# Key-cache re-layout cut to some head pairs, spatial-weight preparation split into loads and compute, and head pair 0's gate projected directly

A Trainium2 kernel in Tile, reviewed for correctness before it was run.

## The reference

~~~python
import jax, jax.numpy as jnp
from jax import lax
import numpy as np
D_MODEL = 1024
BATCH = 1
SEQ = 512
DEPTH = 2
DEC_BATCH = 8
DEC_SEQ = 16
PAST_LEN = 256
CHUNK = 64
N_MIXERS = 2
N_GMLP = (DEPTH + 1) // 2
N_FOX = DEPTH // 2
EXPAND = 2
D_BRANCH = EXPAND * D_MODEL
GMLP_BLOCK = 128
GMLP_GROUPS = 16
GMLP_GROUP_DIM = D_BRANCH // GMLP_GROUPS
FOX_HEADS = 16
FOX_HEAD_DIM = D_BRANCH // FOX_HEADS
Q_BLOCK = 128
PLE_DIM = 256
FORGET_BIAS_INIT = 4.0
RMS_EPS = 1e-6
LN_EPS = 1e-5
kernel_name = "hybrid_gmlp_fox_streaming_step"
def rms_norm(x, g):
    xf = x.astype(jnp.float32)
    y = xf * lax.rsqrt(jnp.mean(xf * xf, axis=-1, keepdims=True) + RMS_EPS)
    return (y * g.astype(jnp.float32)).astype(x.dtype)
def layer_norm(x, g, b):
    xf = x.astype(jnp.float32)
    mu = jnp.mean(xf, axis=-1, keepdims=True)
    var = jnp.mean(jnp.square(xf - mu), axis=-1, keepdims=True)
    y = (xf - mu) * lax.rsqrt(var + LN_EPS) * g.astype(jnp.float32) + b.astype(jnp.float32)
    return y.astype(x.dtype)
def chunk_causal_mask(n):
    i = jnp.arange(n)
    return (i[None, :] // CHUNK) <= (i[:, None] // CHUNK)
def gmlp_branch(h, w_in, ln_g, ln_b, w_s, b_s, w_out):
    B, T, _ = h.shape
    E = D_BRANCH
    proj = h @ w_in
    uv = jax.nn.gelu(proj[..., :2 * E])
    z = proj[..., 2 * E:]
    u = uv[..., :E]
    v = layer_norm(uv[..., E:], ln_g, ln_b)
    n = min(T, GMLP_BLOCK)
    nb = T // n
    wm = jnp.where(chunk_causal_mask(n)[None], w_s[:, :n, :n], 0.0).astype(v.dtype)
    vb = v.reshape(B, nb, n, GMLP_GROUPS, GMLP_GROUP_DIM)
    s = jnp.einsum('gij,bnjgc->bnigc', wm, vb) + b_s[:, :n].T[None, None, :, :, None].astype(v.dtype)
    y = u * s.reshape(B, T, E) * jax.nn.silu(z)
    return y @ w_out, v
def fox_project(h, w_in, b_f):
    B, T, _ = h.shape
    E = D_BRANCH
    proj = h @ w_in
    shp = (B, T, FOX_HEADS, FOX_HEAD_DIM)
    q = proj[..., :E].reshape(shp)
    k = proj[..., E:2 * E].reshape(shp)
    v = proj[..., 2 * E:3 * E].reshape(shp)
    z = proj[..., 3 * E:4 * E]
    logf = jax.nn.log_sigmoid(proj[..., 4 * E:].astype(jnp.float32) + b_f.astype(jnp.float32))
    return q, k, v, z, logf
def fox_attend_prompt(q, k, v, logf):
    B, S, H, dh = q.shape
    scale = dh ** -0.5
    cT = jnp.cumsum(logf, axis=1).transpose(0, 2, 1)
    nq = S // Q_BLOCK
    qb = q.reshape(B, nq, Q_BLOCK, H, dh).transpose(1, 0, 2, 3, 4)
    cqb = cT.reshape(B, H, nq, Q_BLOCK).transpose(2, 0, 1, 3)
    key_pos = jnp.arange(S)
    def block(args):
        qi, ci, start = args
        s = jnp.einsum('bqhd,bkhd->bhqk', qi, k).astype(jnp.float32) * scale
        s = s + ci[..., :, None] - cT[:, :, None, :]
        qpos = start + jnp.arange(Q_BLOCK)
        s = jnp.where(key_pos[None, :] <= qpos[:, None], s, -jnp.inf)
        p = jax.nn.softmax(s, axis=-1).astype(v.dtype)
        return jnp.einsum('bhqk,bkhd->bqhd', p, v)
    o = lax.map(block, (qb, cqb, jnp.arange(nq, dtype=jnp.int32) * Q_BLOCK))
    return o.transpose(1, 0, 2, 3, 4).reshape(B, S, H * dh)
def fox_attend_sample(q, k_new, v_new, logf_new, k_cache, v_cache, logf_cache):
    B, T, H, dh = q.shape
    P = k_cache.shape[1]
    scale = dh ** -0.5
    k = jnp.concatenate([k_cache.astype(k_new.dtype), k_new], axis=1)
    v = jnp.concatenate([v_cache.astype(v_new.dtype), v_new], axis=1)
    cT = jnp.cumsum(jnp.concatenate([logf_cache.astype(jnp.float32), logf_new], axis=1), axis=1).transpose(0, 2, 1)
    s = jnp.einsum('bqhd,bkhd->bhqk', q, k).astype(jnp.float32) * scale
    s = s + cT[:, :, P:, None] - cT[:, :, None, :]
    mask = jnp.arange(P + T)[None, :] <= (P + jnp.arange(T))[:, None]
    s = jnp.where(mask, s, -jnp.inf)
    p = jax.nn.softmax(s, axis=-1).astype(v.dtype)
    return jnp.einsum('bhqk,bkhd->bqhd', p, v).reshape(B, T, H * dh)
def setup_inputs(seed: int = 0) -> dict:
    key = jax.random.key(seed)
    ks = jax.random.split(key, 20)
    f32 = jnp.float32
    E = D_BRANCH
    def nrm(k, shape, scale=1.0):
        return jax.random.normal(k, shape, f32) * scale
    return {
        "x_prompt": nrm(ks[0], (BATCH, SEQ, D_MODEL)),
        "x_sample": nrm(ks[1], (DEC_BATCH, DEC_SEQ, D_MODEL)),
        "cache_fox_k": nrm(ks[2], (N_FOX, DEC_BATCH, PAST_LEN, FOX_HEADS, FOX_HEAD_DIM)),
        "cache_fox_v": nrm(ks[3], (N_FOX, DEC_BATCH, PAST_LEN, FOX_HEADS, FOX_HEAD_DIM)),
        "cache_fox_logf": jax.nn.log_sigmoid(FORGET_BIAS_INIT + nrm(ks[4], (N_FOX, DEC_BATCH, PAST_LEN, FOX_HEADS))),
        "p_prompt": nrm(ks[5], (DEPTH, BATCH, SEQ, PLE_DIM)),
        "p_sample": nrm(ks[6], (DEPTH, DEC_BATCH, DEC_SEQ, PLE_DIM)),
        "norm_pre": 1.0 + 0.1 * nrm(ks[7], (DEPTH, D_MODEL)),
        "norm_post": 1.0 + 0.1 * nrm(ks[8], (DEPTH, D_MODEL)),
        "gmlp_w_in": nrm(ks[9], (N_GMLP, D_MODEL, 3 * E), D_MODEL ** -0.5),
        "gmlp_ln_g": 1.0 + 0.1 * nrm(ks[10], (N_GMLP, E)),
        "gmlp_ln_b": 0.02 * nrm(ks[11], (N_GMLP, E)),
        "gmlp_w_s": nrm(ks[12], (N_GMLP, GMLP_GROUPS, GMLP_BLOCK, GMLP_BLOCK), GMLP_BLOCK ** -0.5),
        "gmlp_b_s": 1.0 + 0.1 * nrm(ks[13], (N_GMLP, GMLP_GROUPS, GMLP_BLOCK)),
        "gmlp_w_out": nrm(ks[14], (N_GMLP, E, D_MODEL), E ** -0.5),
        "fox_w_in": nrm(ks[15], (N_FOX, D_MODEL, 4 * E + FOX_HEADS), D_MODEL ** -0.5),
        "fox_b_f": FORGET_BIAS_INIT + 0.5 * nrm(ks[16], (N_FOX, FOX_HEADS)),
        "fox_w_out": nrm(ks[17], (N_FOX, E, D_MODEL), E ** -0.5),
        "ple_w_proj": nrm(ks[18], (DEPTH, PLE_DIM, D_MODEL), PLE_DIM ** -0.5),
        "ple_w_gate": nrm(ks[19], (DEPTH, D_MODEL, D_MODEL), D_MODEL ** -0.5),
    }
def reference(x_prompt, x_sample, cache_fox_k, cache_fox_v, cache_fox_logf, p_prompt, p_sample,
              norm_pre, norm_post, gmlp_w_in, gmlp_ln_g, gmlp_ln_b, gmlp_w_s, gmlp_b_s, gmlp_w_out,
              fox_w_in, fox_b_f, fox_w_out, ple_w_proj, ple_w_gate):
    xp, xs = x_prompt, x_sample
    gmlp_v_s = []
    fk_p, fv_p, flf_p = [], [], []
    fk_s, fv_s, flf_s = [], [], []
    for i in range(DEPTH):
        j = i // N_MIXERS
        hp = rms_norm(xp, norm_pre[i])
        hs = rms_norm(xs, norm_pre[i])
        if i % N_MIXERS == 0:
            op, _ = gmlp_branch(hp, gmlp_w_in[j], gmlp_ln_g[j], gmlp_ln_b[j], gmlp_w_s[j], gmlp_b_s[j], gmlp_w_out[j])
            os_, vs = gmlp_branch(hs, gmlp_w_in[j], gmlp_ln_g[j], gmlp_ln_b[j], gmlp_w_s[j], gmlp_b_s[j], gmlp_w_out[j])
            gmlp_v_s.append(vs)
        else:
            qp, kp, vp, zp, lfp = fox_project(hp, fox_w_in[j], fox_b_f[j])
            op = (fox_attend_prompt(qp, kp, vp, lfp) * jax.nn.silu(zp)) @ fox_w_out[j]
            qs, ks_, vs_, zs, lfs = fox_project(hs, fox_w_in[j], fox_b_f[j])
            att_s = fox_attend_sample(qs, ks_, vs_, lfs, cache_fox_k[j], cache_fox_v[j], cache_fox_logf[j])
            os_ = (att_s * jax.nn.silu(zs)) @ fox_w_out[j]
            fk_p.append(kp); fv_p.append(vp); flf_p.append(lfp)
            fk_s.append(ks_); fv_s.append(vs_); flf_s.append(lfs)
        xp = xp + rms_norm(op, norm_post[i])
        xs = xs + rms_norm(os_, norm_post[i])
        xp = xp + jax.nn.sigmoid(xp @ ple_w_gate[i]) * (p_prompt[i] @ ple_w_proj[i])
        xs = xs + jax.nn.sigmoid(xs @ ple_w_gate[i]) * (p_sample[i] @ ple_w_proj[i])
    state_gmlp_v_sample = jnp.stack(gmlp_v_s)
    fox_k_prompt = jnp.stack(fk_p)
    fox_v_prompt = jnp.stack(fv_p)
    fox_logf_prompt = jnp.stack(flf_p)
    fox_k_sample = jnp.stack(fk_s)
    fox_v_sample = jnp.stack(fv_s)
    fox_logf_sample = jnp.stack(flf_s)
    return (xp, xs, state_gmlp_v_sample, fox_k_prompt, fox_v_prompt, fox_logf_prompt, fox_k_sample, fox_v_sample, fox_logf_sample)
_drawn_inputs = setup_inputs
def setup_inputs(seed=0):
    import zlib
    import numpy as np
    out = dict(_drawn_inputs(seed))
    spreads = {}
    factors = {'gmlp_ln_b': 2.926}
    for name, (base, spread) in spreads.items():
        noise = np.random.default_rng([zlib.crc32(name.encode()), seed]).standard_normal(out[name].shape)
        drawn = base * np.exp(spread * noise) if base else spread * noise
        out[name] = __import__('jax').numpy.asarray(drawn.astype(out[name].dtype))
    for name, factor in factors.items():
        out[name] = (out[name] * factor).astype(out[name].dtype)
    return out
~~~

## The kernel before

This version passed the check below.

Parts that the change does not touch are left out, as marked.

~~~python
from contextlib import ExitStack, contextmanager
import numpy as np
import concourse.bass as bass
from concourse import mybir
F32 = mybir.dt.float32
F32R = mybir.dt.float32r
AF = mybir.ActivationFunctionType
ALU = mybir.AluOpType
PSUM = bass.MemoryType.PSUM
DRAM = bass.MemoryType.DRAM
P = 128
D = 1024
E = 2048
H = 16
DH = 128
SEQ = 512
NB = 8
TS = 16
PAST = 256
NT = 5
TOK = NT * P
SA = 384
RMS_EPS = 1e-6
LN_EPS = 1e-5
BIG = 1e30
# ... lines 26 to 28 left out
    i = np.arange(P)
    c[:, C_ID:C_ID + P] = np.eye(P)
    c[:, C_BLK:C_BLK + P] = (i[:, None] // TS) == (i[None, :] // TS)
    c[:, C_CM:C_CM + P] = np.where(i[None, :] <= i[:, None], 0.0, BIG)
    for g in range(2):
        c[:, C_SEL + g * P:C_SEL + (g + 1) * P] = (i[None, :] // TS) == (4 * g + i // 32)[:, None]
    c[:, C_TRI:C_TRI + 512] = np.arange(512)[None, :] >= i[:, None]
    c[:, C_T16:C_T16 + TS] = np.arange(TS)[None, :] >= (i % TS)[:, None]
    c[:, C_M16:C_M16 + TS] = np.where(np.arange(TS)[None, :] <= (i % TS)[:, None], 0.0, BIG)
    return c
def hybrid_trunk(tc, x_prompt, x_sample, ck, cv, clf, p_prompt, p_sample, norm_pre, norm_post,
                 g_win, ln_g, ln_b, w_s, b_s, g_wout, f_win, b_f, f_wout, w_proj, w_gate, consts,
                 y_p, y_s, st_v, fk_p, fv_p, fl_p, fk_s, fv_s, fl_s):
    nc = tc.nc
    NRAW, NW = 3, 5
    N_SMALL = 312
    N_R1 = 17664
    N_WARM = 3
    sbuf = tc.alloc_tile_pool(name="sbuf", bufs=1)
    psum = tc.alloc_tile_pool(name="psum", bufs=1, space=PSUM)
    dram = tc.alloc_tile_pool(name="dram", bufs=1, space=DRAM)
    W = sbuf.tile([P, NW * 2048], F32R, name="W")
    WF = sbuf.tile([P, 256], F32R, name="WF")
    A = sbuf.tile([P, 10240], F32R, name="A")
    RAW = sbuf.tile([P, NRAW * 1024], F32, name="RAW")
    CST = sbuf.tile([P, C_N], F32, name="CST")
    SML = sbuf.tile([P, N_SMALL], F32, name="SML")
    R1 = sbuf.tile([P, N_R1], F32, name="R1")
    def second(name, dt):
        pool = tc.alloc_tile_pool(name=name, bufs=1, reuse_waits="tile")
        return pool, pool.tile([P, 10240], dt, name=name + "_t")
    PB = [psum.tile([P, 512], F32, name=f"pb{i}") for i in range(8)]
    x_sc = dram.tile([NT, P, D], F32, name="x_sc")
    y_sc = dram.tile([H, P, TOK], F32, name="y_sc")
    c_sc = dram.tile([H, SEQ], F32, name="c_sc")
    z_sc = dram.tile([H, P, TOK], F32, name="z_sc")
    kc_sc = dram.tile([16, P, 2048], F32, name="kc_sc")
    cs_sc = dram.tile([P, 272], F32, name="cs_sc")
    rs_sc = dram.tile([16, P], F32, name="rs_sc")
# ... lines 68 to 78 left out
    def small(n=1, keep=False):
        name, first, end = ("kept", 0, 172) if keep else ("small", 172, N_SMALL)
        i = counters.get(name, first)
        if i + n > end:
# ... lines 83 to 85 left out
        return SML[:, i:i + n]
    behind = {}
    def dma(out, in_):
        behind["sp"] = nc.sync.dma_start(out=out, in_=in_)
    @contextmanager
    def queued(*engines):
        with ExitStack() as stack:
            for e in engines:
                stack.enter_context(tc.issue_after(behind[e].ins))
            yield
    units = []
    def u_rows(w, r0, c0, k, n):
        units.append((w[r0:r0 + k * P, c0:c0 + n].rearrange("(k p) n -> p k n", p=P), k))
    for p in range(4):
        for kk in range(4):
            u_rows(g_win[0], kk * 256, E + 512 * p, 2, 512)
    for g in range(0, 16, 2):
        for c0 in (0, 2 * E):
            for kk in range(2):
                u_rows(g_win[0], kk * 512, c0 + g * P, 4, 256)
    def u_tail(wout, layer):
        for h in range(2):
            for kk in range(8):
                u_rows(wout[0], kk * 256, h * 512, 2, 512)
        for h in range(2):
            u_rows(w_proj[layer], 0, h * 512, 2, 512)
        for h in range(2):
            for kk in range(4):
                u_rows(w_gate[layer], kk * 256, h * 512, 2, 512)
    u_tail(g_wout, 0)
    def u_pair(p, parts):
        for part in parts:
            for kk in range(2):
                u_rows(f_win[0], kk * 512, part * E + p * 256, 4, 256)
    u_pair(0, (2, 1))
    Z0 = len(units)
    for p in range(7):
        u_pair(p, (3,))
    Z1 = len(units)
    u_pair(0, (0,))
    for p in range(1, 8):
        u_pair(p, (2, 1, 0) if p < 7 else (2, 1, 0, 3))
    n1 = len(units)
    u_tail(f_wout, 1)
    SEVEN = ((16, 48, 14208), (Z0, Z1, 13504))
    items = []
    raw_slot, raw_last = [], [-1] * (NRAW + 1)
    part_of = {}
    for i in range(len(units)):
        part = next((x for x in SEVEN if x[0] <= i < x[1]), None)
        if part is None:
            items.append((i, None))
        elif i % 2 == part[0] % 2:
            items += [(i, j) for j in range(4)]
            part_of[i] = part
        if part and i == part[0]:
            raw_last[NRAW] = i
        z = min(range(NRAW + (part is not None)), key=lambda z: raw_last[z])
        raw_last[z] = i
        raw_slot.append(RAW[:, z * 1024:z * 1024 + 1024] if z < NRAW else r1(part[2], 1024))
    few = range(Z1, n1 + 12)
    place, last_use = [], [-1] * (2 * NW)
    state = {"raw": 0, "used": 0, "sums": None}
    def raw_of(i):
        return raw_slot[i]
    def fetch(upto):
        while state["raw"] < min(upto, len(units)):
            ap, k = units[state["raw"]]
            dma(raw_of(state["raw"]).rearrange("p (k n) -> p k n", k=k), ap)
            state["raw"] += 1
    def left_operands(i, j):
        (a11, a21), (a12, a22) = ([raw_of(r).rearrange("p (k n) -> p k n", k=4)[:, :, z:z + P] for z in (0, P)] for r in (i, i + 1))
        sf = state["sums"]
        s2, s3, s1, s4 = (sf[:, z * 512:z * 512 + 512].rearrange("p (k n) -> p k n", k=4) for z in range(4))
        if j == 0:
            for o, a, b, op in ((s1, a21, a22, ALU.add), (s2, s1, a11, ALU.subtract), (s3, a11, a21, ALU.subtract),
                                (s4, a12, s2, ALU.subtract)):
                nc.gpsimd.tensor_tensor(out=o, in0=a, in1=b, op=op)
        return (a11, sf[:, :1024], sf[:, 1024:2048], raw_of(i + 1))[j]
    def prefetch(upto, i0=0):
        while len(place) < min(upto, len(items)):
            i = len(place)
            u, j = items[i]
            taken = {z for k in range(i0, i) for z in place[k]}
            step = 1 if j == 0 else 2
            free = [z for z in range(0, 2 * (NW - (u in few)), step) if not taken & set(range(z, z + step))]
            if not free:
                return
            z = min(free, key=lambda z: max(last_use[z:z + step]))
            place.append(range(z, z + step))
            last_use[z:z + step] = [i] * step
            fetch(u + 1 if j is None else u + 2)
            o, n = z * 1024, step * 512
            hi, lo = W[:, o:o + n], W[:, o + n:o + 2 * n]
# ... lines 180 to 248 left out
    SPLITS = ((0, SA), (SA, TOK))
# ... lines 250 to 257 left out
    def run(steps):
        while True:
            try:
                next(steps)
            except StopIteration as e:
                return e.value
    def interleave(steps, pieces):
        now, todo = 0.0, sorted(pieces, key=lambda x: x[0])
        for took in steps:
# ... lines 267 to 271 left out
    pool2, R2 = second("r2a", F32)
    def r2(o, n, p=P):
        return R2[:p, o:o + n]
    def x_dma(eng, t, h):
        eng.dma_start(out=r2(t * D + h * 512, 512), in_=tok_rows(xin_p, xin_s, t)[:, h * 512:(h + 1) * 512])
    grow, ones = r2(7168, D, 1), r2(8192, P, 1)
    warm = r2(8320, 512)
    nc.vector.memset(warm, 0.0)
    nc.vector.memset(ones, 1.0)
# ... lines 281 to 295 left out
    for t in range(NT):
        x, xn = r2(t * D, D), r2(5120 + (t % 2) * D, D)
        ss = [small(), small()]
        nc.scalar.activation(out=xn[:, :512], in_=x[:, :512], func=AF.Square, accum_out=ss[0])
        nc.vector.scalar_tensor_tensor(out=xn[:, 512:], in0=x[:, 512:], scalar=1.0, in1=x[:, 512:], op0=ALU.mult, op1=ALU.mult,
                                       accum_out=ss[1])
        sq = small()
        nc.vector.tensor_tensor(out=sq, in0=ss[0], in1=ss[1], op=ALU.add)
        rs = rstd_of(sq, RMS_EPS)
        for h in range(2):
            hs = slice(h * 512, (h + 1) * 512)
            nc.vector.scalar_tensor_tensor(out=xn[:, hs], in0=x[:, hs], scalar=rs, in1=gb[h], op0=ALU.mult, op1=ALU.mult)
        transposed_split(xn, lambda c: h_hi[:, 4 * c:4 * c + 4, t * P:(t + 1) * P],
                         lambda c: h_lo[:, 4 * c:4 * c + 4, t * P:(t + 1) * P], (5, 6, 7))
        prefetch(t + 1)
    o_ln, o_sum, o_th = 15232, 16256, 17216
    HT = TOK // 2
    pool2.release()
    pool2 = tc.alloc_tile_pool(name="r2t", bufs=1, reuse_waits="tile")
    TB = pool2.tile([P, 7680], F32R, name="tb")
    SF = pool2.tile([P, 2560], F32, name="sf")
    state["sums"] = SF[:, :2048]
    def quarter(i, j):
        return tuple(z[:, 4 * i:4 * i + 4, j * HT:(j + 1) * HT] for z in (h_hi, h_lo))
    def right_sum(i):
        return tuple(TB[:, z:z + 4 * HT].rearrange("p (k n) -> p k n", k=4) for z in (i * 2560, i * 2560 + 1280))
    def right_operands(base, t3, eng):
        b11, b12, b21, b22 = (r1(base + z * 1280, 1280).rearrange("p (k n) -> p k n", k=4) for z in range(4))
        for q, (i, j) in zip((b11, b12, b21, b22), ((0, 0), (0, 1), (1, 0), (1, 1))):
            hi, lo = quarter(i, j)
            eng.tensor_tensor(out=q, in0=f(hi), in1=f(lo), op=ALU.add)
        for o, a, b, dst in ((b11, b12, b11, 0), (b12, b22, b12, t3), (b22, b22, b11, 1), (b21, b21, b22, 2)):
            nc.vector.tensor_tensor(out=o, in0=a, in1=b, op=ALU.subtract)
            if dst is not None:
                split(*right_sum(dst), o)
        return b12
    laid = iter([(p, bg, hh, qd) for p in range(8) for bg in range(2) for hh in range(2) for qd in range(4)])
    def lay_k(n):
        with queued("sp"):
            for _ in range(n):
                p, bg, hh, qd = next(laid)
                d = slice(qd * 32, (qd + 1) * 32)
                dma(kc_sc[2 * p + bg, d, hh * 1024:(hh + 1) * 1024].rearrange("j (n d) -> j n d", d=32),
                    ck[0, 4 * bg:4 * bg + 4, :, 2 * p + hh, d].rearrange("b (c j) d -> j (b c) d", j=32))
    def v_at(p, t):
        return r1(p * 2560 + t * 512, 512)
    lng, lnb = small(16, keep=True), small(16, keep=True)
    def spatial_constants():
        wa = r1(7680, 2048).rearrange("p (g j) -> p g j", g=16)
        gb, sums, rows = r1(9728, P), r1(9856, 16), r1(9984, P, 16)
        dma(gb[:16], ln_g[0].rearrange("(g c) -> g c", c=P))
        dma(gb[16:32], ln_b[0].rearrange("(g c) -> g c", c=P))
        dma(wa, w_s[0].rearrange("g i j -> i g j"))
        nc.vector.tensor_reduce(out=sums[0:64], in_=wa[0:64, :, 0:64], op=ALU.add, axis=mybir.AxisListType.X)
        nc.vector.tensor_reduce(out=sums[64:128], in_=wa[64:128], op=ALU.add, axis=mybir.AxisListType.X)
        b = bank()
        nc.tensor.transpose(out=b[:, :32], in_=gb[:32], identity=ident[:32, :32])
        nc.tensor.transpose(out=b[:16, 32:160], in_=sums, identity=ident)
        nc.scalar.activation(out=lng, in_=b[:, :16], func=AF.Copy)
        nc.scalar.activation(out=lnb, in_=b[:, 16:32], func=AF.Copy)
        nc.scalar.activation(out=rows, in_=b[:16, 32:160], func=AF.Copy)
        dma(rs_sc, rows)
    stats = [small(24, keep=True) for _ in range(NT)]
    for p in range(4):
        if p == 2:
            with queued("act", "dve", "sp"):
                spatial_constants()
        out = [bank((0, 1, 2, 3, 4, 5, 6, 7)) for _ in range(NT)]
        for kk in range(4):
            (w,) = weights(1)
            for t in range(NT):
                for j in range(2):
                    k = 2 * kk + j
                    mm3(out[t], h_at(k, t * P, (t + 1) * P), (w[0][:, j], w[1][:, j]), k == 0, k == 7)
            lay_k(2)
            if (p, kk) == (1, 1):
                with queued("act", "dve"):
                    b12 = right_operands(10240, None, nc.vector)
            if (p, kk) == (3, 1):
                split(*quarter(0, 1), b12)
        for t in range(NT):
            behind["act"] = nc.scalar.activation(out=v_at(p, t), in_=out[t], func=AF.Gelu_apprx_tanh)
            behind["dve"] = nc.vector.bn_stats(out=stats[t][:, 6 * p:6 * p + 6], in_=v_at(p, t))
    def load_ln(p):
        dma(r1(o_ln, 512), ln_g[0, p * 512:(p + 1) * 512].partition_broadcast(P))
        dma(r1(o_ln + 512, 512), ln_b[0, p * 512:(p + 1) * 512].partition_broadcast(P))
    with queued("sp"):
        load_ln(0)
    fetch(20)
    mu, rs, shift = [], [], []
    for t in range(NT):
        mv = small(2, keep=True)
        nc.vector.bn_aggr(out=mv, in_=stats[t].rearrange("p (a b) -> p a b", b=6))
        mu.append(mv[:, 0:1])
        rs.append(rstd_of(mv[:, 1:2], LN_EPS, mean=True, keep=True))
        if t < 4:
            shift.append(small(keep=True))
            nc.vector.scalar_tensor_tensor(out=shift[t], in0=mv[:, 0:1], scalar=-1.0, in1=rs[t], op0=ALU.mult, op1=ALU.mult)
    def layer_norm_panel(p):
        for t in range(4):
            nc.scalar.activation(out=v_at(p, t), in_=v_at(p, t), func=AF.Identity, scale=rs[t], bias=shift[t])
        v = v_at(p, 4)
        nc.vector.scalar_tensor_tensor(out=v, in0=v, scalar=mu[4], in1=r1(o_ln, 512), op0=ALU.subtract, op1=ALU.mult)
        nc.vector.scalar_tensor_tensor(out=v, in0=v, scalar=rs[4], in1=r1(o_ln + 512, 512), op0=ALU.mult, op1=ALU.add)
        dma(st_v[0].rearrange("b q e -> (b q) e")[:, p * 512:(p + 1) * 512], v)
        if p < 3:
            load_ln(p + 1)
    T = 10240
    o_u, o_tz = T, T + 1280
    o_wsr, o_wm, o_ws, o_bs, o_ax, o_A = (T + 2560 + z for z in (0, 256, 512, 768, 1024, 1152))
    w16 = r1(o_A, 256).rearrange("p (g j) -> p g j", g=16)
    assert o_A + 256 <= SEVEN[0][2]
    for b in range(NB):
        dma(w16[b * TS:(b + 1) * TS], w_s[0, :, :TS, :TS].rearrange("g i j -> i g j"))
    for z in range(2):
        nc.gpsimd.memset(r1(o_wm + z * P, P)[64:128, 0:64], 0.0)
    SPA = (4, 5, 6, 7)
    spb = SF[:, 2048 + HT:2048 + HT + P], r1(o_th + HT, P)
    def spatial_weights(g):
        z = g % 2
        raw, wm, ws, ax = r1(o_wsr + z * P, P), r1(o_wm + z * P, P), r1(o_ws + z * P, P), r1(o_ax, P)
        dma(raw, w_s[0, g])
        dma(r1(o_bs + z * P, P), b_s[0, g].partition_broadcast(P))
        dma(spb[z], rs_sc[g].partition_broadcast(P))
        nc.vector.scalar_tensor_tensor(out=spb[z], in0=spb[z], scalar=lnb[:, g:g + 1], in1=r1(o_bs + z * P, P), op0=ALU.mult, op1=ALU.add)
        nc.vector.tensor_tensor(
            out=ax.rearrange("p (b j) -> p b j", b=NB), in0=blk.rearrange("p (b j) -> p b j", b=NB),
            in1=w16[:, g:g + 1, :].broadcast_to([P, NB, TS]), op=ALU.mult)
        b = bank(SPA)
        nc.tensor.transpose(out=b[:, :P], in_=raw, identity=ident)
        nc.tensor.transpose(out=b[:, P:2 * P], in_=ax, identity=ident)
        nc.scalar.activation(out=wm[0:64, :], in_=b[0:64, 0:P], func=AF.Copy)
        nc.scalar.activation(out=wm[64:128, 64:128], in_=b[64:128, 64:P], func=AF.Copy)
        nc.scalar.activation(out=ws, in_=b[:, P:2 * P], func=AF.Copy)
    def uv_of(g):
        return r1(o_u + (g % 2) * TOK, TOK), r1(o_tz + (g % 2) * TOK, TOK)
    def y0_at(g):
        return r1(g // 4 * 2560, 2560).rearrange("p (t n) -> p t n", t=NT)[:, :, (g % 4) * P:(g % 4 + 1) * P]
    HALF = (slice(0, HT), slice(HT, TOK))
    UZ = (0, 1, 2, 3)
    def seven_products(into, done, t3, o_sum):
        rights = (quarter(0, 0), right_sum(1), t3, right_sum(0), quarter(1, 1), quarter(1, 0), right_sum(2))
        m1, u2, u3 = (r1(o_sum + z * HT, HT) for z in range(3))
        def total(i, j, a, b):
            nc.vector.tensor_tensor(out=into(i, j), in0=a, in1=b, op=ALU.add)
            done(i, j, into(i, j))
        for n, (w, right) in enumerate(zip(seven_left(), rights)):
            o = bank(UZ)[:, :HT]
            for k in range(4):
                mm3(o, (w[0][:, k], w[1][:, k]), (right[0][:, k], right[1][:, k]), k == 0, k == 3)
            if n == 0:
                nc.scalar.activation(out=m1, in_=o, func=AF.Copy)
            elif n == 1:
                nc.vector.tensor_tensor(out=u2, in0=m1, in1=o, op=ALU.add)
            elif n == 2:
                nc.vector.tensor_tensor(out=u3, in0=u2, in1=o, op=ALU.add)
            elif n == 3:
                total(1, 1, u3, o)
                nc.vector.tensor_tensor(out=u2, in0=u2, in1=o, op=ALU.add)
            elif n == 4:
                total(0, 1, u2, o)
            elif n == 5:
                total(0, 0, m1, o)
            else:
                total(1, 0, u3, o)
    def gate_spatial(g):
        u, tz = uv_of(g)
        nc.vector.scalar_tensor_tensor(out=tz, in0=tz, scalar=0.5, in1=u, op0=ALU.mult, op1=ALU.mult)
        z = g % 2
        wm, ws, bs = r1(o_wm + z * P, P), r1(o_ws + z * P, P), r1(o_bs + z * P, P)
        b0, b1 = bank(SPA), bank(SPA)
        pnl, c0 = g // 4, (g % 4) * P
        for t in range(4):
            nc.tensor.matmul(b0[:, t * P:(t + 1) * P], v_at(pnl, t)[:, c0:c0 + P], wm, start=True, stop=True)
        nc.tensor.matmul(b1[:, :P], v_at(pnl, 4)[:, c0:c0 + P], ws, start=True, stop=True)
        y = y0_at(g)
        nc.vector.scalar_tensor_tensor(out=y[:, :4], in0=b0.rearrange("p (t i) -> p t i", t=4), scalar=lng[:, g:g + 1],
                                       in1=spb[z].unsqueeze(1).broadcast_to([P, 4, P]), op0=ALU.mult, op1=ALU.add)
        nc.vector.tensor_tensor(
            out=y[:, 4].rearrange("p (t i) -> p t i", t=NB), in0=b1[:, :P].rearrange("p (t i) -> p t i", t=NB),
            in1=bs[:, :TS].unsqueeze(1).broadcast_to([P, NB, TS]), op=ALU.add)
        nc.vector.tensor_tensor(out=y, in0=y, in1=tz.rearrange("p (t i) -> p t i", t=NT), op=ALU.mult)
        if g + 2 < 16:
            spatial_weights(g + 2)
    def finish_u(g, i, j, c):
        nc.scalar.activation(out=uv_of(g + i)[0][:, HALF[j]], in_=c, func=AF.Gelu_apprx_tanh)
    def finish_z(g, i, j, c):
        th = (r1(o_th, HT), SF[:, 2048:2048 + HT])[j]
        behind["act"] = nc.scalar.activation(out=th, in_=c, func=AF.Tanh, scale=0.5)
        behind["dve"] = nc.vector.scalar_tensor_tensor(out=uv_of(g + i)[1][:, HALF[j]], in0=th, scalar=1.0, in1=c, op0=ALU.add, op1=ALU.mult)
    layer_norm_panel(0)
    spatial_weights(0)
    spatial_weights(1)
    for g in range(0, 16, 2):
        for part, finish in ((0, finish_u), (1, finish_z)):
            seven_products(lambda i, j: uv_of(g + i)[part][:, HALF[j]], lambda i, j, c: finish(g, i, j, c), quarter(0, 1), o_sum)
            lay_k(4)
        if g < 6:
            with queued("act", "dve"):
                layer_norm_panel(1 + g // 2)
        for i in range(2):
            gate_spatial(g + i)
    def tail(layer, y_at, first_banks, attention=None):
        nonlocal pool2
        last = layer == 1
        x1 = [r1(t * D, D) for t in range(NT)]
        pp = [r1(5120 + t * D, D) for t in range(NT)]
        o0 = [r1(10240 + t * 512, 512) for t in range(NT)]
        o_xn, o_tmp, o_tg = 10240, 13824, 14848
        gpost, gpre = r1(12800, D), r1(15872, D)
        pr = [r1(14848 + t * 256, 256) for t in range(NT)]
        pT = [A[:, z:z + 2 * TOK].rearrange("p (k n) -> p k n", k=2) for z in (7680, 7680 + 2 * TOK)]
        psf = p_sample[layer].rearrange("b q d -> (b q) d")
        def embedding_input(banks):
            for t in range(NT):
                dma(pr[t], tok_rows(p_prompt[layer, 0], psf, t))
            dma(gpost, norm_post[layer].partition_broadcast(P))
            for t in range(NT):
                b = bank(banks)
# ... lines 515 to 524 left out
        def split_y(upto):
            nonlocal ready
            while ready < min(upto, 32):
                y, parts = y_at(ready % 16, ready // 16), (y_part(ready, 0), y_part(ready, 1))
                split(*(parts if last else (x.rearrange("p (t n) -> p t n", t=NT) for x in parts)), y)
                ready += 1
        ss = []
        halves = (first_banks, (5, 6, 7, 0, 1))
        def out_steps(h, kks):
            out = [PB[i] for i in halves[h]]
            for kk in kks:
                (w,) = weights(1)
                if not last:
                    lay_k(2)
                split_y(min(2 * kk + 4, 14) if attention and h == 0 and kk < 7 else 16 * h + 2 * kk + 6)
                if h == 1 and kk == 2 and last:
                    embedding_input((2, 3, 4))
                if h == 1 and kk == 5:
                    for t in range(NT):
                        dma(x1[t], tok_rows(xin_p, xin_s, t) if not last else x_sc[t])
                for t in range(NT):
                    for j in range(2):
                        g = 2 * kk + j
                        i, ts = 16 * h + g, slice(t * P, (t + 1) * P)
                        mm3(out[t], (y_part(i, 0)[:, ts], y_part(i, 1)[:, ts]), (w[0][:, j], w[1][:, j]), g == 0, g == 15)
                    yield 1.36
# ... lines 551 to 609 left out
    PRJ, ATT = (0, 1, 2, 3), (4, 5, 6)
    RA, RC, RD = 0, 15424, 10240
# ... lines 612 to 639 left out
    assert o <= 7456
    def forget_logits():
        for (a, b) in SPLITS:
            pb = bank(ATT)
# ... lines 644 to 650 left out
            nc.scalar.activation(out=fT[:, a:b], in_=pb[:32, :b - a], func=AF.Copy)
    def log_forget():
        pb = bank(ATT)
        for t in range(NT):
# ... lines 655 to 705 left out
    fv_rows = lambda p, t: (fv_p[0, 0, t * P:(t + 1) * P, 2 * p:2 * p + 2, :] if t < 4
                            else fv_s[0, :, :, 2 * p:2 * p + 2, :].rearrange("b q h d -> (b q) h d"))
    def project_v(p):
        v = v_of(p)
        ws = weights(2)
        for t in range(NT):
# ... lines 712 to 718 left out
            dma(fv_rows(p, t), v[:, t].rearrange("p (h d) -> p h d", h=2))
    def project_k(p):
        ws = weights(2)
        for hh in range(2):
# ... lines 723 to 745 left out
    def make_z(p):
        zst = r1((7456, 15168)[p % 2], 2 * TOK)
        def into(i, j):
            return zst[:, i * TOK:(i + 1) * TOK][:, HALF[j]]
        def done(i, j, c):
# ... lines 751 to 754 left out
        dma(z_sc[2 * p:2 * p + 2].rearrange("h p t -> p h t"), zst.rearrange("p (h t) -> p h t", h=2))
    def z_again(p):
        dma(r1(RA + (p % 2) * 4608 + 3328, 2 * TOK).rearrange("p (h t) -> p h t", h=2), z_sc[2 * p:2 * p + 2].rearrange("h p t -> p h t"))
    def project_z(p):
        ws = weights(2)
        for hh in range(2):
            tz = z_of(2 * p + hh)
            banks = yield from channel_steps(ws, hh, PRJ)
            for (a, b), ps in zip(SPLITS, banks):
                nc.scalar.activation(out=tz[:, a:b], in_=ps[:, :b - a], func=AF.Tanh, scale=0.5)
                nc.vector.scalar_tensor_tensor(out=tz[:, a:b], in0=tz[:, a:b], scalar=1.0, in1=ps[:, :b - a], op0=ALU.add, op1=ALU.mult)
    def project(p, parts):
        for part in parts:
            yield from part(p)
    def y_of(h):
        return r1(o_y0 if h % 2 == 0 else o_y1, TOK)
    def prompt_pieces(h):
        p, hh = h // 2, h % 2
        q, k, v = q_of(h), k_of(h), v_of(p)
        w0, w1 = r2(o_W0 + (h % 2) * 512, 512), r2(o_W1, 512)
        zs = (NW - 1) * 2048
        qh, ql, kh, kl = (W[:, zs + z * 512:zs + (z + 1) * 512] for z in range(4))
        O = PB[7]
        prs, pts = {}, {}
        def load():
            dma(w0, c_sc[h].partition_broadcast(P))
        def setup():
            split(kh, kl, k)
            split(qh, ql, q)
            nc.vector.tensor_tensor(
                out=w1.rearrange("p (t j) -> p t j", t=4), in0=w0.rearrange("p (t j) -> p t j", t=4),
                in1=causal.unsqueeze(1).broadcast_to([P, 4, P]), op=ALU.add)
        def scores(i):
            n = (i + 1) * P
            d = slice(i * P, n)
            S = bank(ATT)
            if i:
                mm3(S[:, :n], (qh[:, d], ql[:, d]), (kh[:, :n], kl[:, :n]), True, True)
            else:
                nc.tensor.matmul(S[:, :n], q[:, d], k[:, :n], start=True, stop=True)
            pr = prs[i] = ring("P", (r2(o_P, 512), r2(o_P + 512, 512), r1(o_P2, 512)))
            m = small()
            init = -3e38
# ... lines 798 to 813 left out
            for j in range(i + 1):
                nc.tensor.transpose(out=tb[:, j * P:(j + 1) * P], in_=pr[:, j * P:(j + 1) * P], identity=ident)
            pt = pts[i] = r1(o_PT + ring("PT", (0, 1)) * 512, 512)
            nc.scalar.activation(out=pt[:, :n], in_=tb[:, :n], func=AF.Copy)
        def values(i):
            d, pt = slice(i * P, (i + 1) * P), pts[i]
            for j in range(i + 1):
                nc.tensor.matmul(O[:, d], v[:, j, hh * P:(hh + 1) * P], pt[:, j * P:(j + 1) * P], start=(j == 0), stop=(j == i))
            if i == 3:
                nc.vector.scalar_tensor_tensor(out=y_of(h)[:, :512], in0=O, scalar=0.5, in1=z_of(h)[:, :512], op0=ALU.mult, op1=ALU.mult)
        return load, setup, scores, turn, values
    def kv_of(p, bg):
        i = 2 * p + bg
        kr = r2(o_K, 2048).rearrange("p (h b n) -> p h b n", h=2, b=4)
        kt = r2(o_KT, 2176).rearrange("p (h b k) -> p h b k", h=2, b=4)
        vv = [r2(o_V + (2 * i + z) % 3 * 1024, 1024).rearrange("p (b t n) -> p b t n", b=2, t=2) for z in range(2)]
        return kr, kt, vv
    def load_k(p, bg):
        dma(r2(o_K, 2048), kc_sc[2 * p + bg])
    def load_v(p, bg):
        for z, vv in enumerate(kv_of(p, bg)[2]):
            b = 4 * bg + 2 * z
            dma(vv.rearrange("p b t n -> p (b t) n"), cv[0, b:b + 2, :, 2 * p:2 * p + 2, :].rearrange("b (t k) h d -> k (b t) (h d)", k=P))
    def turn_k(p, bg):
        kr, kt, _ = kv_of(p, bg)
        for hh in range(2):
            for bl in range(4):
                nc.vector.transpose(out=kt[:, hh, bl, :PAST], in_=kr[:, hh, bl])
            nc.gpsimd.tensor_copy(out=kt[:, hh, :, PAST:], in_=kn_of(2 * p + hh)[:, 64 * bg:64 * bg + 64].rearrange("p (b k) -> p b k", b=4))
    def sample_pieces(p, bg):
        i = 2 * p + bg
        Wc = r1(o_Ws + (i % 2) * 272, 272)
        pr = r1(o_Ps + (i % 2) * 400, 400)
        pt = r1(o_PTs + (i % 2) * 384, 384)
        os_ = r1(o_os + (i % 2) * 256, 256)
        _, kt, vv = kv_of(p, bg)
        kept = {}
        def masks():
            dma(Wc, cs_sc[16 * p + 8 * bg:16 * p + 8 * bg + 8].unsqueeze(1).broadcast_to([8, TS, 272]))
            nc.gpsimd.tensor_tensor(out=Wc[:, PAST:], in0=Wc[:, PAST:], in1=CST[:, C_M16:C_M16 + TS], op=ALU.add)
        def scores():
            S = bank(ATT)
            for hh in range(2):
                qp = qpad(2 * p + hh)
                for bl in range(4):
                    nc.tensor.matmul(S[32 * bl:32 * bl + 32, :272], qp[:, 4 * bg + bl].rearrange("p h q -> p (h q)"),
                                     kt[:, hh, bl], start=(hh == 0), stop=(hh == 1))
            m, nm, sm, ri = small(), small(), small(), small()
# ... lines 862 to 867 left out
            nc.vector.tensor_tensor(
                out=pr[:, 272:].rearrange("p (b k) -> p b k", b=NB),
                in0=CST[:, C_SEL + bg * P:C_SEL + (bg + 1) * P].rearrange("p (b k) -> p b k", b=NB),
                in1=pr[:, PAST:272].unsqueeze(1).broadcast_to([P, NB, TS]), op=ALU.mult)
        def turn():
# ... lines 873 to 876 left out
        def values():
            O = bank(ATT)
# ... lines 879 to 884 left out
        def gate():
# ... lines 886 to 888 left out
            for hh in range(2):
                h = 2 * p + hh
                cs = slice(512 + 64 * bg, 512 + 64 * bg + 64)
                y = y_of(h)[:, cs].rearrange("p (b q) -> p b q", b=4)
                o_ = tb[:, hh * P:(hh + 1) * P].rearrange("p (b h q) -> p b h q", b=4, h=2)[:, :, hh, :]
                nc.vector.scalar_tensor_tensor(out=y, in0=o_, scalar=0.5, in1=z_of(h)[:, cs].rearrange("p (b q) -> p b q", b=4),
                                               op0=ALU.mult, op1=ALU.mult)
        return masks, scores, turn, values, gate
    def prompt_times(h, t0, step):
        load, setup, scores, turn, values = prompt_pieces(h)
        res = [(t0 - 12, load), (t0 - step + 0.1, setup)]
        for i in range(4):
            for after, f in ((0, scores), (7.5, turn), (12.5, values)):
                res.append((t0 + step * i + after, lambda f=f, i=i: f(i)))
        return res
    def sample_times(p, bg, t0):
        masks, scores, turn, values, gate = sample_pieces(p, bg)
        return [(t0 - 10, masks), (t0, scores), (t0 + 7.5, turn), (t0 + 12.5, values), (t0 + 17.5, gate)]
    def kv_times(p, bg, t0):
        return [(t0 - 2, lambda: load_v(p, bg)), (t0 - 4, lambda: turn_k(p, bg))]
    def store_y(p):
        for hh in range(2):
            dma(y_sc[2 * p + hh], y_of(2 * p + hh))
    def y_again(g, half):
        if g >= 14:
            return y_of(g)
        if half == 0 and 7 <= g < 11:
            return f(A[:, 7680 + (g - 7) * TOK:7680 + (g - 6) * TOK])
        return r1(g * TOK, TOK) if g < 7 else r2((g - 7) * TOK, TOK)
    def load_y(heads, half):
        for g in heads:
            dma(y_again(g, half), y_sc[g])
    PARTS = (project_v, project_k, project_q)
    interleave(project(0, PARTS[:2]), [(8.0, lambda: right_operands(12544, 3, nc.gpsimd)), (16.0, forget_logits), (23.0, log_forget)])
    for p in range(7):
        make_z(p)
        if p == 1:
            forget_sums()
    pool2.release()
    pool2, R2 = second("r2b", F32)
    run(project_q(0))
    length, step = 43, 4.2
    for p in range(7):
        t0, t1 = (12, 27) if p == 0 else (5, length / 2)
        pieces = [(t0 - 14, lambda p=p: z_again(p))]
        if p == 0:
            pieces.append((0, lambda: load_k(0, 0)))
        pieces += kv_times(p, 0, t0) + kv_times(p, 1, t1) + sample_times(p, 0, t0) + sample_times(p, 1, t1)
        pieces += [(t0 - 3, lambda p=p: load_k(p, 1)), (t1 - 3, lambda p=p: load_k(p + 1, 0))]
        for hh in range(2):
            pieces += prompt_times(2 * p + hh, 2 + 4 * step * hh, step)
        interleave(project(p + 1, PARTS), pieces)
        store_y(p)
    load_y(range(7), 0)
    now = 14.0
    pieces = [(now + 0.1, lambda: load_y(range(7, 11), 0)), (now + 20, lambda: load_y(range(11, 14), 0)),
              (now + 30, lambda: load_y(range(7, 11), 1))]
    pieces += kv_times(7, 0, 1) + [(-2, lambda: load_k(7, 1))] + sample_times(7, 0, 1) + kv_times(7, 1, 16) + sample_times(7, 1, 16)
    for hh in range(2):
        pieces += prompt_times(14 + hh, 4 + 21 * hh, 5.2)
    interleave(project_z(7), [x for x in pieces if x[0] <= now])
    ATT = (5, 6)
    o_junk = r2(9200, 512)
    tail(1, y_again, (0, 1, 2, 3, 4), [(t - now, g) for t, g in pieces if t > now])
    pool2.release()
    dram.release()
    psum.release()
    sbuf.release()
_INS = ['x_prompt', 'x_sample', 'cache_fox_k', 'cache_fox_v', 'cache_fox_logf', 'p_prompt', 'p_sample', 'norm_pre', 'norm_post',
        'gmlp_w_in', 'gmlp_ln_g', 'gmlp_ln_b', 'gmlp_w_s', 'gmlp_b_s', 'gmlp_w_out', 'fox_w_in', 'fox_b_f', 'fox_w_out',
        'ple_w_proj', 'ple_w_gate']
_OUTS = [(1, 512, 1024), (8, 16, 1024), (1, 8, 16, 2048), (1, 1, 512, 16, 128), (1, 1, 512, 16, 128), (1, 1, 512, 16),
         (1, 8, 16, 16, 128), (1, 8, 16, 16, 128), (1, 8, 16, 16)]
def kernel(**inputs):
    import concourse.bacc as _bacc
    import concourse.tile as _tile
    from concourse.bass_utils import run_bass_kernel_spmd as _run
    nc = _bacc.Bacc("TRN2", target_bir_lowering=False, num_devices=1)
    arrays, args = {}, []
# ... lines 968 to 970 left out
    for name, a in arrays.items():
        args.append(nc.dram_tensor(name, a.shape, mybir.dt.from_np(a.dtype), kind="ExternalInput").ap())
    for i, shape in enumerate(_OUTS):
        args.append(nc.dram_tensor(f"out_{i}", shape, F32, kind="ExternalOutput").ap())
    with _tile.TileContext(nc, schedule_with_timeline_sim=True) as tc:
        hybrid_trunk(tc, *args)
    res = _run(nc, [arrays], core_ids=[0])
    return tuple(res.results[0][f"out_{i}"] for i in range(len(_OUTS)))
~~~

## The change

The change takes DMA and vector work off the busy middle of the gMLP layer. Only the first `LAID` head pairs of the cached keys are rearranged ahead of time through `kc_sc`, and later pairs are read straight from `ck` in `load_k`. The loads for each spatial weight are issued early by `spatial_loads`, and the compute runs behind the u products. Head pair 0's gate is projected in place by `project_z`, which saves one round trip through `z_sc`.

~~~diff
--- before.py
+++ after.py
@@ -1,4 +1,5 @@
+import itertools
 from contextlib import ExitStack, contextmanager
 import numpy as np
 import concourse.bass as bass
 from concourse import mybir
@@ -43,8 +44,9 @@
     NRAW, NW = 3, 5
     N_SMALL = 312
     N_R1 = 17664
     N_WARM = 3
+    LAID = 5
     sbuf = tc.alloc_tile_pool(name="sbuf", bufs=1)
     psum = tc.alloc_tile_pool(name="psum", bufs=1, space=PSUM)
     dram = tc.alloc_tile_pool(name="dram", bufs=1, space=DRAM)
     W = sbuf.tile([P, NW * 2048], F32R, name="W")
@@ -116,11 +118,11 @@
     def u_pair(p, parts):
         for part in parts:
             for kk in range(2):
                 u_rows(f_win[0], kk * 512, part * E + p * 256, 4, 256)
-    u_pair(0, (2, 1))
+    u_pair(0, (2, 1, 3))
     Z0 = len(units)
-    for p in range(7):
+    for p in range(1, 7):
         u_pair(p, (3,))
     Z1 = len(units)
     u_pair(0, (0,))
     for p in range(1, 8):
@@ -328,13 +330,12 @@
             nc.vector.tensor_tensor(out=o, in0=a, in1=b, op=ALU.subtract)
             if dst is not None:
                 split(*right_sum(dst), o)
         return b12
-    laid = iter([(p, bg, hh, qd) for p in range(8) for bg in range(2) for hh in range(2) for qd in range(4)])
+    laid = iter([(p, bg, hh, qd) for p in range(LAID) for bg in range(2) for hh in range(2) for qd in range(4)])
     def lay_k(n):
         with queued("sp"):
-            for _ in range(n):
-                p, bg, hh, qd = next(laid)
+            for p, bg, hh, qd in itertools.islice(laid, n):
                 d = slice(qd * 32, (qd + 1) * 32)
                 dma(kc_sc[2 * p + bg, d, hh * 1024:(hh + 1) * 1024].rearrange("j (n d) -> j n d", d=32),
                     ck[0, 4 * bg:4 * bg + 4, :, 2 * p + hh, d].rearrange("b (c j) d -> j (b c) d", j=32))
     def v_at(p, t):
@@ -410,14 +411,16 @@
     for z in range(2):
         nc.gpsimd.memset(r1(o_wm + z * P, P)[64:128, 0:64], 0.0)
     SPA = (4, 5, 6, 7)
     spb = SF[:, 2048 + HT:2048 + HT + P], r1(o_th + HT, P)
+    def spatial_loads(g):
+        z = g % 2
+        dma(r1(o_wsr + z * P, P), w_s[0, g])
+        dma(r1(o_bs + z * P, P), b_s[0, g].partition_broadcast(P))
+        dma(spb[z], rs_sc[g].partition_broadcast(P))
     def spatial_weights(g):
         z = g % 2
         raw, wm, ws, ax = r1(o_wsr + z * P, P), r1(o_wm + z * P, P), r1(o_ws + z * P, P), r1(o_ax, P)
-        dma(raw, w_s[0, g])
-        dma(r1(o_bs + z * P, P), b_s[0, g].partition_broadcast(P))
-        dma(spb[z], rs_sc[g].partition_broadcast(P))
         nc.vector.scalar_tensor_tensor(out=spb[z], in0=spb[z], scalar=lnb[:, g:g + 1], in1=r1(o_bs + z * P, P), op0=ALU.mult, op1=ALU.add)
         nc.vector.tensor_tensor(
             out=ax.rearrange("p (b j) -> p b j", b=NB), in0=blk.rearrange("p (b j) -> p b j", b=NB),
             in1=w16[:, g:g + 1, :].broadcast_to([P, NB, TS]), op=ALU.mult)
@@ -436,9 +439,9 @@
     def seven_products(into, done, t3, o_sum):
         rights = (quarter(0, 0), right_sum(1), t3, right_sum(0), quarter(1, 1), quarter(1, 0), right_sum(2))
         m1, u2, u3 = (r1(o_sum + z * HT, HT) for z in range(3))
         def total(i, j, a, b):
-            nc.vector.tensor_tensor(out=into(i, j), in0=a, in1=b, op=ALU.add)
+            behind["dve"] = nc.vector.tensor_tensor(out=into(i, j), in0=a, in1=b, op=ALU.add)
             done(i, j, into(i, j))
         for n, (w, right) in enumerate(zip(seven_left(), rights)):
             o = bank(UZ)[:, :HT]
             for k in range(4):
@@ -475,22 +478,25 @@
             out=y[:, 4].rearrange("p (t i) -> p t i", t=NB), in0=b1[:, :P].rearrange("p (t i) -> p t i", t=NB),
             in1=bs[:, :TS].unsqueeze(1).broadcast_to([P, NB, TS]), op=ALU.add)
         nc.vector.tensor_tensor(out=y, in0=y, in1=tz.rearrange("p (t i) -> p t i", t=NT), op=ALU.mult)
         if g + 2 < 16:
-            spatial_weights(g + 2)
+            spatial_loads(g + 2)
     def finish_u(g, i, j, c):
-        nc.scalar.activation(out=uv_of(g + i)[0][:, HALF[j]], in_=c, func=AF.Gelu_apprx_tanh)
+        behind["act"] = nc.scalar.activation(out=uv_of(g + i)[0][:, HALF[j]], in_=c, func=AF.Gelu_apprx_tanh)
     def finish_z(g, i, j, c):
         th = (r1(o_th, HT), SF[:, 2048:2048 + HT])[j]
         behind["act"] = nc.scalar.activation(out=th, in_=c, func=AF.Tanh, scale=0.5)
         behind["dve"] = nc.vector.scalar_tensor_tensor(out=uv_of(g + i)[1][:, HALF[j]], in0=th, scalar=1.0, in1=c, op0=ALU.add, op1=ALU.mult)
     layer_norm_panel(0)
-    spatial_weights(0)
-    spatial_weights(1)
+    spatial_loads(0)
+    spatial_loads(1)
     for g in range(0, 16, 2):
         for part, finish in ((0, finish_u), (1, finish_z)):
             seven_products(lambda i, j: uv_of(g + i)[part][:, HALF[j]], lambda i, j, c: finish(g, i, j, c), quarter(0, 1), o_sum)
-            lay_k(4)
+            if part == 0:
+                with queued("act", "dve"):
+                    spatial_weights(g)
+                    spatial_weights(g + 1)
         if g < 6:
             with queued("act", "dve"):
                 layer_norm_panel(1 + g // 2)
         for i in range(2):
@@ -828,9 +834,17 @@
         kt = r2(o_KT, 2176).rearrange("p (h b k) -> p h b k", h=2, b=4)
         vv = [r2(o_V + (2 * i + z) % 3 * 1024, 1024).rearrange("p (b t n) -> p b t n", b=2, t=2) for z in range(2)]
         return kr, kt, vv
     def load_k(p, bg):
-        dma(r2(o_K, 2048), kc_sc[2 * p + bg])
+        if p < LAID:
+            dma(r2(o_K, 2048), kc_sc[2 * p + bg])
+            return
+        kr, _, _ = kv_of(p, bg)
+        for hh in range(2):
+            for qd in range(4):
+                d = slice(qd * 32, (qd + 1) * 32)
+                dma(kr[d, hh].rearrange("p b (c d) -> p (b c) d", d=32),
+                    ck[0, 4 * bg:4 * bg + 4, :, 2 * p + hh, d].rearrange("b (c j) d -> j (b c) d", j=32))
     def load_v(p, bg):
         for z, vv in enumerate(kv_of(p, bg)[2]):
             b = 4 * bg + 2 * z
             dma(vv.rearrange("p b t n -> p (b t) n"), cv[0, b:b + 2, :, 2 * p:2 * p + 2, :].rearrange("b (t k) h d -> k (b t) (h d)", k=P))
@@ -918,22 +932,21 @@
     def load_y(heads, half):
         for g in heads:
             dma(y_again(g, half), y_sc[g])
     PARTS = (project_v, project_k, project_q)
-    interleave(project(0, PARTS[:2]), [(8.0, lambda: right_operands(12544, 3, nc.gpsimd)), (16.0, forget_logits), (23.0, log_forget)])
-    for p in range(7):
+    interleave(project(0, (project_v, project_k, project_z)),
+               [(8.0, lambda: right_operands(12544, 3, nc.gpsimd)), (24.0, forget_logits), (30.0, log_forget)])
+    for p in range(1, 7):
         make_z(p)
-        if p == 1:
+        if p == 2:
             forget_sums()
     pool2.release()
     pool2, R2 = second("r2b", F32)
     run(project_q(0))
     length, step = 43, 4.2
     for p in range(7):
         t0, t1 = (12, 27) if p == 0 else (5, length / 2)
-        pieces = [(t0 - 14, lambda p=p: z_again(p))]
-        if p == 0:
-            pieces.append((0, lambda: load_k(0, 0)))
+        pieces = [(t0 - 14, lambda p=p: z_again(p))] if p else [(0, lambda: load_k(0, 0))]
         pieces += kv_times(p, 0, t0) + kv_times(p, 1, t1) + sample_times(p, 0, t0) + sample_times(p, 1, t1)
         pieces += [(t0 - 3, lambda p=p: load_k(p, 1)), (t1 - 3, lambda p=p: load_k(p + 1, 0))]
         for hh in range(2):
             pieces += prompt_times(2 * p + hh, 2 + 4 * step * hh, step)
~~~

## The check

The check is the build for the chip, then a run in the instruction-level simulator with its race detector on. The run must end, and the outputs must be finite and agree with the reference within bounds. The ways it can end:

A. it passes
B. a data race: two accesses to the same memory (SBUF, PSUM or DRAM) that nothing orders, a PSUM bank conflict among them
C. a semaphore race: a wait that different increments can meet, or an increment or clear that is not ordered with a wait and can change what the wait sees
D. deadlock or hang: instructions wait on each other for ever, whether the build finds the cycle, the simulator stops, or the run times out
E. NaN or inf turns up in an output or on the way
F. wrong values: finite, but they differ from the reference by more than the check allows
G. a read of memory that was never written or still holds another tile's data, or an access out of bounds
H. the build refuses the kernel: no space, an operand or instruction that the hardware rules do not allow, or a check of the builder such as low-precision accumulation
I. the chip stops the program with an error

## The review, before the run

**Key cache through `kc_sc` (least trusted).** The only writer is `lay_k`, which draws from `laid`. The only reader is `load_k`.

Count before the change:
- Gate-panel loop: 4 `p` × 4 `kk` × `lay_k(2)` = 32.
- Group loop: 8 `g` × 2 parts × `lay_k(4)` = 64.
- Layer-0 tail: `if not last: lay_k(2)` over 2 halves × 8 `kk` = 32. All 8 `kk` must run, because `g == 15` closes each accumulation.

The sum is 128, exactly 8·2·2·4. The old `next(laid)` would have raised on a 129th draw. The omitted lines therefore hold no further call.

Count after the change: `laid` holds `LAID`·2·2·4 = 80 entries, and `lay_k(4)` is gone from the group loop. The draws are 32 + 32 = 64. With 16 entries per pair, pairs 0 to 3 are laid and all 16 entries of pair 4 stay in the iterator. `itertools.islice(laid, n)` guards only against drawing too many, and nothing asserts that `laid` is exhausted.

`load_k` still takes the scratch path for `p < LAID`, so pair 4 reads `kc_sc[8]` and `kc_sc[9]`. `load_k(p + 1, 0)` at p = 3 and `load_k(p, 1)` at p = 4 both do so. No instruction writes those rows. `kc_sc` is one tile with other rows written, so its allocation hides nothing, and no dependency exists to wait on.

The simulator holds NaN there. The NaN goes into `r2(o_K, 2048)`, through `nc.vector.transpose` in `turn_k` into `kt`, and into the sample scores of heads 8 and 9. From there it would reach `y_s` through the output projection.

**Direct `load_k` for pairs 5 to 7: safe.** The source pattern is the one `lay_k` used. The destination `kr[d, hh]`, viewed as `p (b c) d`, matches the scratch layout `hh*1024 + n*32 + d`. Eight DMAs cover 4 × 32 partitions and both heads.

**Spatial split: safe.**
- Loads for g = 0 and 1 come first, and `gate_spatial(g)` issues g + 2 after its last use of `spb[z]` and `bs`.
- `spatial_weights(g)` and `(g + 1)` run before the gates that use `wm` and `ws`. The last pair, 14 and 15, was loaded by gates 12 and 13.
- `spb` sits beyond `th`: 2048 + 320 + 128 = 2496 of 2560 in `SF`, and 17536 + 128 = 17664 = `N_R1`.

**Queue edges: safe.** `behind["act"]` and `behind["dve"]` are set in `finish_u` and `total`, earlier on the same engines, so `queued("act", "dve")` closes no cycle.

**Weight units: consistent.** `Z0` moves from 78 to 80 and `Z1` stays 92. The order v, k, z for pair 0, then z for 1 to 6, then q matches the calls. Pairs in the seven-product range still start on an even index. The extra raw slot at 13504 is first filled later than before, so `right_operands(12544, ...)` gains distance.

**Gate for pair 0: mostly safe.** `project_z(0)` writes `z_of(0)`, and `z_again` is skipped for p = 0, so the unwritten `z_sc[0:2]` is never read. `z_again` puts that area at 3328 to 4608 of `R1`. Where the forget-gate temporaries begin is not shown, which leaves a small risk of wrong values. `forget_sums` still follows two `make_z` calls.

**PSUM: safe.** `project_z` uses `PRJ`, the forget pieces use `ATT`, and `make_z` uses `UZ`, as before.

The missing 16 copies are decided by counting. The first fault is a read of unwritten scratch. The remaining doubt is whether it is reported as that read or as the NaN it brings.

Chances: A 0.03, B 0.02, C 0.01, D 0.02, E 0.36, F 0.03, G 0.51, H 0.01, I 0.01.

Forecast: G.

## The result

The version produced NaN or inf.

~~~text
NonfiniteError: kc_sc_82 has 262144 nan elements, 100%
~~~

## The repair

A later version passed the same check. Against the failing version:

~~~diff
--- before.py
+++ after.py
@@ -362,19 +362,20 @@
             with queued("act", "dve", "sp"):
                 spatial_constants()
         out = [bank((0, 1, 2, 3, 4, 5, 6, 7)) for _ in range(NT)]
         for kk in range(4):
             (w,) = weights(1)
             for t in range(NT):
                 for j in range(2):
                     k = 2 * kk + j
                     mm3(out[t], h_at(k, t * P, (t + 1) * P), (w[0][:, j], w[1][:, j]), k == 0, k == 7)
-            lay_k(2)
+            if (p, kk) > (0, 1):
+                lay_k(3)
             if (p, kk) == (1, 1):
                 with queued("act", "dve"):
                     b12 = right_operands(10240, None, nc.vector)
             if (p, kk) == (3, 1):
                 split(*quarter(0, 1), b12)
         for t in range(NT):
             behind["act"] = nc.scalar.activation(out=v_at(p, t), in_=out[t], func=AF.Gelu_apprx_tanh)
             behind["dve"] = nc.vector.bn_stats(out=stats[t][:, 6 * p:6 * p + 6], in_=v_at(p, t))
     def load_ln(p):
@@ -535,19 +536,19 @@
                 split(*(parts if last else (x.rearrange("p (t n) -> p t n", t=NT) for x in parts)), y)
                 ready += 1
         ss = []
         halves = (first_banks, (5, 6, 7, 0, 1))
         def out_steps(h, kks):
             out = [PB[i] for i in halves[h]]
             for kk in kks:
                 (w,) = weights(1)
                 if not last:
-                    lay_k(2)
+                    lay_k(3)
                 split_y(min(2 * kk + 4, 14) if attention and h == 0 and kk < 7 else 16 * h + 2 * kk + 6)
                 if h == 1 and kk == 2 and last:
                     embedding_input((2, 3, 4))
                 if h == 1 and kk == 5:
                     for t in range(NT):
                         dma(x1[t], tok_rows(xin_p, xin_s, t) if not last else x_sc[t])
                 for t in range(NT):
                     for j in range(2):
                         g = 2 * kk + j
~~~

## Which parts matter

Each of these was run through the same check:

- only the part of the repair at lines 371 to 371 (from `lay_k(2)`) of the failing version: produced NaN or inf, as before
- only the part of the repair at lines 544 to 544 (from `lay_k(2)`) of the failing version: passed the check

## Why

**The fault.** The change removes a call that supplied half of the copies into `kc_sc`, and does not reduce the demand to match.

Each `lay_k(n)` call takes `n` entries from `laid`. Before the change, the calls drew:
- 4 × 4 × `lay_k(2)` = 32 in the panel loop;
- 8 × 2 × `lay_k(4)` = 64 in the group loop;
- 2 × 8 × `lay_k(2)` = 32 in the layer-0 tail.

That is 128, exactly the size of the old iterator.

After the change, `LAID = 5` gives 5 × 2 × 2 × 4 = 80 entries. The group loop's `lay_k(4)` is gone, so only 32 + 32 = 64 are drawn. Each head pair takes 16 entries, so pairs 0 to 3 are written and pair 4 gets nothing. `kc_sc[8]` and `kc_sc[9]` have no writer.

`load_k` still takes the scratch path for `p < LAID`. Its line `dma(r2(o_K, 2048), kc_sc[2 * p + bg])` therefore reads those rows when p is 4. The simulator fills memory never written with NaN. One row of `kc_sc` is 128 × 2048 = 262144 elements, the count in the message, and "100%" means that none of the row's eight pieces was laid. In code order the first such read is `load_k(p + 1, 0)` in the trip p = 3, which reads `kc_sc[8]`.

The old loop's `next(laid)` guarded only against too many draws. `itertools.islice(laid, n)` stops quietly when the iterator ends, and nothing checks that it did end.

**The repair.** The later hunk, `lay_k(3)` in the tail, is the cure. It draws 2 × 8 × 3 = 48, and 32 + 48 = 80 fits the iterator exactly. Run alone, it passed. It writes the missing data and does not merely silence the check.

The earlier hunk does not cure by itself. `if (p, kk) > (0, 1)` leaves 14 of 16 trips, and 14 × 3 = 42. With the tail's 32 that makes 74, six short of 80. The six are pieces of `kc_sc[9]`, and that run again produced NaN or inf. In the full repair the calls ask for 42 + 48 = 90, and `islice` absorbs the surplus ten. The earlier hunk is thus not needed for the check; it moves the copies and adds slack.

A smaller alternative is `LAID = 4`, which would match the 64 draws and send pair 4 through the direct path (not run).

**Not settled.** The message does not say which row it found; either row of pair 4 fits the count. The message of the run with only the earlier hunk is not printed, so its origin in `kc_sc[9]` rests on the count.

## On a chip

Yes, it would do harm: nothing writes those rows, so the DMA would fetch whatever that DRAM held, and the sample attention of heads 8 and 9 would use it as cached keys, spoiling `y_s`. This rests on the code; what unwritten HBM holds on a chip is not shown, so the result may be finite and wrong rather than NaN.

## The review in hindsight

The review named the cause but chose another letter: G at 0.51, with E at 0.36. Its count was right and decided the matter: "The draws are 32 + 32 = 64", against 80 entries, which leaves `kc_sc[8]` and `kc_sc[9]` unwritten. It also inferred, from the old total of 128, that the omitted tail lines hold no further call. The repair run that passed with exactly 32 + 48 = 80 draws agrees with that.

The step that went wrong was the last one, "whether it is reported as that read or as the NaN it brings". The review had already written "The simulator holds NaN there". An ordinary in-bounds read of a DRAM tile that belongs to no other tile therefore meets NaN data, and that pointed to E. The review leaned instead on the wording "read of unwritten scratch".

It also followed the NaN onward through `turn_k` and the scores to `y_s`. The tool named the scratch tensor `kc_sc` itself, and none of those later steps appears in the message.

## What to carry to other kernels

When work is handed out from a shared iterator at several call sites, sum the draws over every trip again whenever a call is removed or the total is changed, and compare the sum with what the consumers read. Replacing `next` with `itertools.islice` turns an overdraw into silence and leaves an underdraw as silent as it was, so check that the iterator is exhausted. In this simulator, a scratch row that no instruction writes showed up as 100% NaN with the element count of one row; by the count of draws the whole gap was two rows, so the message alone does not give its size.
